# A change to a kernel

A Trainium2 kernel in Tile. Each change is traced through the code before it is run; then its result is given, and at the end why.

## The inputs

From the reference program:

~~~python
D_MODEL = 1024
BATCH = 1
SEQ = 2048
DEPTH = 1
D_MIX = D_MODEL
A_HEADS = 4
A_HEAD_DIM = 128
A_WIDTH = A_HEADS * A_HEAD_DIM
SGU_CHUNK = 128
B_HEADS = 4
B_HEAD_V = 128
B_HEAD_K = 64
B_WIDTH_V = B_HEADS * B_HEAD_V
B_WIDTH_K = B_HEADS * B_HEAD_K
GATE_RANK = 16
GATE_TAU = 16.0
GLA_CHUNK = 64
OFF_U = 0
OFF_V = OFF_U + A_WIDTH
OFF_Q = OFF_V + A_WIDTH
OFF_K = OFF_Q + B_WIDTH_K
OFF_BV = OFF_K + B_WIDTH_K
OFF_G = OFF_BV + B_WIDTH_V
OFF_LR = OFF_G + B_WIDTH_V
D_IN = OFF_LR + GATE_RANK
D_FF = 2816
CONV_K = 3
EPS = 1e-6
kernel_name = "hybrid_sgu_gla_convffn_block"
_first_inputs = setup_inputs
_narrow_inputs = setup_inputs
~~~

The reference program's inputs, by name, type and shape:

~~~text
x: float32 [1, 2048, 1024]
norm_mix_pre: float32 [1, 1024]
w_in: float32 [1, 1024, 2576]
sgu_ln_g: float32 [1, 512]
sgu_ln_b: float32 [1, 512]
sgu_w_s: float32 [1, 4, 128, 128]
sgu_b: float32 [1, 4, 128]
gla_w_gk: float32 [1, 16, 256]
gla_b_gk: float32 [1, 256]
gla_norm_g: float32 [1, 128]
w_out: float32 [1, 1024, 1024]
norm_mix_post: float32 [1, 1024]
norm_ffn_pre: float32 [1, 1024]
w_up: float32 [1, 1024, 5632]
conv_w: float32 [1, 3, 5632]
conv_b: float32 [1, 5632]
w_down: float32 [1, 2816, 1024]
norm_ffn_post: float32 [1, 1024]
~~~

## The kernel

This version passes the check below.

~~~python
from contextlib import ExitStack
import concourse.bass as bass
from concourse import mybir
from concourse.masks import make_identity
from concourse._compat import with_exitstack
F32 = mybir.dt.float32
F32R = mybir.dt.float32r
BF16 = mybir.dt.bfloat16
U32 = mybir.dt.uint32
AF = mybir.ActivationFunctionType
ALU = mybir.AluOpType
AX = mybir.AxisListType
PSUM = bass.MemoryType.PSUM
DRAM = bass.MemoryType.DRAM
P = 128
D = 1024
S = 2048
KT = D // P
T = 512
NB = S // T
TT = T // P
NH = 4
EPS = 1e-6
DFF = 2816
NPAIR = DFF // P
LEVELS = (64, 32, 16, 8, 4, 2, 1)
GROUPS = ((0, 6), (6, 12), (12, 18), (18, 22))
TAU = 16.0
@with_exitstack
def layer_kernel(ctx, tc, x, w_ch, w_gl, w_tk, w_o, w_up, w_dn, w_gk, wsT, cols, conv, rows, sgub,
                 lvl, tri, sel, out):
    nc = tc.nc
    V, A, G, PE = nc.vector, nc.scalar, nc.gpsimd, nc.tensor
    const = ctx.enter_context(tc.tile_pool(name="const", bufs=1))
    com = ctx.enter_context(tc.tile_pool(name="com", bufs=2))
    pp = ctx.enter_context(tc.tile_pool(name="pp", bufs=4, space=PSUM))
    dram = ctx.enter_context(tc.tile_pool(name="dram", bufs=1, space=DRAM))
    def bank(name, acc=False):
        return pp.tile([P, 512], F32, tag="acc" if acc else "ps", name=name)
    mix_d = [dram.tile([T, D], F32, tag=f"mix{b}", name=f"mix{b}") for b in range(NB)]
    ident = const.tile([P, P], F32, name="ident")
    make_identity(nc, ident)
    col_sb = const.tile([P, 32], F32, name="col_sb")
    nc.scalar.dma_start(out=col_sb, in_=cols)
    c_pre, c_ffn = col_sb[:, 0:8], col_sb[:, 8:16]
    c_lng, c_gk, c_gn = col_sb[:, 16:20], col_sb[:, 20:22], col_sb[:, 22:23]
    mhalf = const.tile([P, 8], F32, name="mhalf")
    V.memset(mhalf, -0.5)
    def split_lo(eng, lo, full, hi):
        eng.tensor_tensor(out=lo, in0=full, in1=hi.bitcast(F32), op=ALU.subtract)
    wcount = [0]
    def weight(src, n, name, eng=None):
        raw = com.tile([P, 1056], F32, tag="wraw", name=f"r{name}", bufs=2)
        nc.sync.dma_start(out=raw[:, :n], in_=src)
        hi = com.tile([P, 1056], F32R, tag="whi", name=f"h{name}", bufs=3)
        lo = com.tile([P, 1056], F32R, tag="wlo", name=f"l{name}", bufs=3)
        A.copy(out=hi[:, :n], in_=raw[:, :n])
        wcount[0] += 1
        split_lo(G if wcount[0] % 2 else V, lo[:, :n], raw[:, :n], hi[:, :n])
        return hi, lo
    def rstd_of(ms, n, inv, name):
        r = com.tile([P, 8], F32, tag="rstd", name=name, bufs=8)
        V.tensor_scalar(out=r[:, :n], in0=ms, scalar1=inv, scalar2=EPS, op0=ALU.mult, op1=ALU.add)
        G.tensor_tensor(out=r[:, :n], in0=r[:, :n], in1=mhalf[:, :n], op=ALU.pow)
        return r
    def sumsq(src, name):
        junk = com.tile([P, D], BF16, tag="junk", name=f"j{name}", bufs=1)
        ss = com.tile([P, 1], F32, tag="ss", name=f"s{name}", bufs=8)
        A.activation(out=junk, in_=src, func=AF.Square, accum_out=ss)
        return ss
    def to_channels(xt, gcol, name):
        hi, lo = [], []
        for kt in range(KT):
            ps = bank(f"{name}t{kt}")
            for t in range(TT):
                PE.transpose(out=ps[:, t * P:(t + 1) * P], in_=xt[t][:, kt * P:(kt + 1) * P],
                             identity=ident)
            a = com.tile([P, T], F32R, tag="hhi", name=f"{name}hi{kt}", bufs=KT)
            b = com.tile([P, T], F32R, tag="hlo", name=f"{name}lo{kt}", bufs=KT)
            A.activation(out=a, in_=ps, func=AF.Identity, scale=gcol[:, kt:kt + 1])
            V.scalar_tensor_tensor(out=b, in0=ps, scalar=gcol[:, kt:kt + 1], in1=a.bitcast(F32),
                                   op0=ALU.mult, op1=ALU.subtract)
            hi.append(a)
            lo.append(b)
        return hi, lo
    def chan_mm(ps, hi, lo, hh, hl, m=P):
        for kt in range(KT):
            sl = slice(kt * m, (kt + 1) * m)
            PE.matmul(ps, lhsT=hi[:, sl], rhs=hh[kt], start=(kt == 0), stop=False)
            PE.matmul(ps, lhsT=hi[:, sl], rhs=hl[kt], start=False, stop=False)
            PE.matmul(ps, lhsT=lo[:, sl], rhs=hh[kt], start=False, stop=(kt == KT - 1))
    def token_steps(srcs, kper, n, hh, hl, name, done):
        nk = kper * len(srcs)
        ps = [bank(f"{name}a{t}", acc=True) for t in range(TT)]
        for i, src in enumerate(srcs):
            hi, lo = weight(src, kper * n, f"{name}w{i}")
            for t in range(TT):
                for j in range(kper):
                    kt = i * kper + j
                    a = hh[kt][:, t * P:(t + 1) * P]
                    b = hl[kt][:, t * P:(t + 1) * P]
                    sl = slice(j * n, (j + 1) * n)
                    PE.matmul(ps[t][:, :n], lhsT=a, rhs=hi[:, sl], start=(kt == 0), stop=False)
                    PE.matmul(ps[t][:, :n], lhsT=a, rhs=lo[:, sl], start=False, stop=False)
                    PE.matmul(ps[t][:, :n], lhsT=b, rhs=hi[:, sl], start=False, stop=(kt == nk - 1))
                if i == len(srcs) - 1:
                    done(t, ps[t])
            yield
    def run(steps):
        for _ in steps:
            pass
    def weave(main, side, ratio):
        side = iter(side)
        due = 0.0
        for _ in main:
            due += ratio
            while due >= 1.0:
                next(side, None)
                due -= 1.0
        run(side)
    def mix_phase(mp, late):
        one = mp.enter_context(tc.tile_pool(name="one", bufs=1))
        w1 = mp.enter_context(tc.tile_pool(name="w1", bufs=2))
        wg_sb = one.tile([16, 256], F32, name="wg_sb")
        nc.scalar.dma_start(out=wg_sb, in_=w_gk)
        sel_sb = one.tile([P, 2], F32, name="sel_sb")
        nc.scalar.dma_start(out=sel_sb, in_=sel)
        lvl_sb = one.tile([P, len(LEVELS) * 64], U32, name="lvl_sb")
        nc.scalar.dma_start(out=lvl_sb, in_=lvl)
        ws_sb = one.tile([P, NH, P], F32, name="ws_sb")
        nc.scalar.dma_start(out=ws_sb, in_=wsT)
        tri_sb = one.tile([P, P], F32, name="tri_sb")
        nc.scalar.dma_start(out=tri_sb, in_=tri)
        ch_sb = one.tile([P, NH, P], F32, name="ch_sb")
        nc.scalar.dma_start(out=ch_sb, in_=sgub.partition_broadcast(P))
        def sgu_consts():
            lnb = w1.tile([P, 512], F32, tag="u", name="lnb")
            nc.scalar.dma_start(out=lnb, in_=rows[2, 0:512].partition_broadcast(P))
            V.tensor_tensor(out=ws_sb, in0=ws_sb, in1=tri_sb.unsqueeze(1).to_broadcast([P, NH, P]),
                            op=ALU.mult)
            ps = bank("chps")
            for h in range(NH):
                PE.matmul(ps[:, h * P:(h + 1) * P], lhsT=lnb[:, h * P:(h + 1) * P], rhs=ws_sb[:, h, :],
                          start=True, stop=True)
            V.tensor_tensor(out=ch_sb, in0=ch_sb, in1=ps.rearrange("p (h t) -> p h t", h=NH), op=ALU.add)
        ones = one.tile([P, P], F32, name="ones")
        V.memset(ones, 1.0)
        state = one.tile([P, 2, 256], F32, name="state")
        V.memset(state, 0.0)
        attn = []
        for i in range(2):
            t = one.tile([P, 2, 2, 2, P], F32, name=f"attn{i}")
            G.memset(t, 0.0)
            attn.append(t)
        klow = []
        for i in range(2):
            t = one.tile([P, 2, 256], F32, name=f"klow{i}")
            G.memset(t, 0.0)
            klow.append(t)
        def mix_in(b, prev):
            n = f"b{b}"
            xt = []
            for t in range(TT):
                xa = com.tile([P, D], F32, tag="xin", name=f"{n}x{t}", bufs=4)
                r0 = b * T + t * P
                nc.sync.dma_start(out=xa, in_=x[r0:r0 + P, :])
                ss = sumsq(xa, f"{n}x{t}")
                r = rstd_of(ss, 1, 1.0 / D, f"{n}r{t}")
                V.tensor_scalar(out=xa, in0=xa, scalar1=r[:, 0:1], scalar2=None, op0=ALU.mult)
                xt.append(xa)
            hh, hl = to_channels(xt, c_pre, n)
            lrT_ps = bank(f"{n}lrT")
            lr = w1.tile([P, TT, 16], F32, tag="lr", name=f"{n}lr", bufs=1)
            vb = [w1.tile([P, 512], F32, tag="vb", name=f"{n}vb{t}", bufs=4) for t in range(TT)]
            def evac_lr(t, ps):
                V.tensor_copy(out=lr[:, t, :], in_=ps[:, 0:16])
                A.copy(out=vb[t][:, 0:248], in_=ps[:, 16:264])
            run(token_steps([w_gl[0, i] for i in range(2)], 4, 264, hh, hl, f"{n}g0", evac_lr))
            for t in range(TT):
                PE.transpose(out=lrT_ps[0:16, t * P:(t + 1) * P], in_=lr[:, t, :], identity=ident)
            lrT = w1.tile([16, T], F32, tag="z", name=f"{n}lrT", bufs=1)
            V.tensor_copy(out=lrT, in_=lrT_ps[0:16, :])
            cum = w1.tile([P, 2, T], F32, tag="cum", name=f"{n}cum", bufs=1)
            for ht in range(2):
                zp = bank(f"{n}z{ht}")
                PE.matmul(zp, lhsT=wg_sb[:, ht * P:(ht + 1) * P], rhs=lrT, start=True, stop=True)
                e = w1.tile([P, T], F32, tag="lv", name=f"{n}ze{ht}", bufs=4)
                m = w1.tile([P, T], F32, tag="lv", name=f"{n}zm{ht}", bufs=4)
                A.activation(out=e, in_=zp, func=AF.Abs, bias=c_gk[:, ht:ht + 1])
                V.tensor_scalar(out=m, in0=zp, scalar1=c_gk[:, ht:ht + 1], scalar2=0.0,
                                op0=ALU.add, op1=ALU.min)
                A.activation(out=e, in_=e, func=AF.Exp, scale=-1.0)
                A.activation(out=e, in_=e, func=AF.Ln, bias=1.0)
                V.tensor_tensor(out=m, in0=m, in1=e, op=ALU.subtract)
                for c in range(TT):
                    cs = slice(c * P, (c + 1) * P)
                    V.tensor_tensor_scan(out=cum[:, ht, cs], data0=ones, data1=m[:, cs], initial=0.0,
                                         op0=ALU.mult, op1=ALU.add)
            qT = w1.tile([P, 2, T], F32, tag="qT", name=f"{n}q", bufs=1)
            kT = w1.tile([P, 2, T], F32, tag="kT", name=f"{n}k", bufs=1)
            for i in range(4):
                hi, lo = weight(w_ch[i], D, f"{n}qk{i}")
                ps = bank(f"{n}qk{i}")
                chan_mm(ps, hi, lo, hh, hl)
                if i < 2:
                    A.activation(out=qT[:, i, :], in_=ps, func=AF.Copy, scale=0.125)
                else:
                    A.copy(out=kT[:, i - 2, :], in_=ps)
            run(token_steps([w_gl[1, i] for i in range(2)], 4, 264, hh, hl, f"{n}g1",
                            lambda t, ps: A.copy(out=vb[t][:, 248:512], in_=ps[:, 0:264])))
            oh = [late.tile([P, T], F32R, tag="ohi", name=f"{n}oh{h}", bufs=4) for h in range(NH)]
            ol = [late.tile([P, T], F32R, tag="olo", name=f"{n}ol{h}", bufs=4) for h in range(NH)]
            ohb = late.tile([P, NH, T], F32R, tag="ohb", name=f"{n}ohb", bufs=1)
            olb = late.tile([P, NH, T], F32R, tag="olb", name=f"{n}olb", bufs=1)
            sg = [w1.tile([P, 512], F32, tag="sg", name=f"{n}sg{t}", bufs=4) for t in range(TT)]
            if b == 0:
                sgu_consts()
            def side():
                if prev is not None:
                    yield from mix_out(b - 1, *prev)
                def gate(t, ps):
                    A.activation(out=sg[t], in_=ps, func=AF.Abs)
                    A.activation(out=sg[t], in_=sg[t], func=AF.Exp, scale=-1.0)
                    A.activation(out=sg[t], in_=sg[t], func=AF.Ln, bias=1.0)
                    V.scalar_tensor_tensor(out=sg[t], in0=ps, scalar=0.0, in1=sg[t], op0=ALU.min,
                                           op1=ALU.subtract)
                    A.activation(out=sg[t], in_=sg[t], func=AF.Exp)
                    V.tensor_tensor(out=sg[t], in0=sg[t], in1=ps, op=ALU.mult)
                yield from token_steps([w_tk[0, i] for i in range(4)], 2, 512, hh, hl, f"{n}g", gate)
                va = [w1.tile([P, 512], F32, tag="va", name=f"{n}va{t}", bufs=4) for t in range(TT)]
                def norm_va(t, ps):
                    v = va[t]
                    A.activation(out=v, in_=ps, func=AF.Gelu)
                    st = w1.tile([P, 6], F32, tag="bns", name=f"{n}st{t}", bufs=4)
                    mv = w1.tile([P, 2], F32, tag="bna", name=f"{n}mv{t}", bufs=4)
                    V.bn_stats(out=st, in_=v)
                    V.bn_aggr(out=mv, in_=st)
                    r = rstd_of(mv[:, 1:2], 1, 1.0, f"{n}lr{t}")
                    V.tensor_scalar(out=v, in0=v, scalar1=mv[:, 0:1], scalar2=r[:, 0:1],
                                    op0=ALU.subtract, op1=ALU.mult)
                yield from token_steps([w_tk[1, i] for i in range(4)], 2, 512, hh, hl, f"{n}va", norm_va)
                for h in range(NH):
                    hi, lo = weight(w_ch[4 + h], D, f"{n}u{h}")
                    ps = bank(f"{n}u{h}")
                    chan_mm(ps, hi, lo, hh, hl)
                    u = w1.tile([P, T], F32, tag="u", name=f"{n}u{h}")
                    A.activation(out=u, in_=ps, func=AF.Gelu)
                    zp = bank(f"{n}sz{h}")
                    for t in range(TT):
                        PE.matmul(zp[:, t * P:(t + 1) * P], lhsT=va[t][:, h * P:(h + 1) * P],
                                  rhs=ws_sb[:, h, :], start=True, stop=True)
                    z = w1.tile([P, T], F32, tag="z", name=f"{n}zs{h}", bufs=1)
                    V.scalar_tensor_tensor(out=z.rearrange("p (c t) -> p c t", c=TT),
                                           in0=zp.rearrange("p (c t) -> p c t", c=TT),
                                           scalar=c_lng[:, h:h + 1],
                                           in1=ch_sb[:, h:h + 1, :].to_broadcast([P, TT, P]),
                                           op0=ALU.mult, op1=ALU.add)
                    V.tensor_tensor(out=z, in0=z, in1=u, op=ALU.mult)
                    A.copy(out=oh[h], in_=z)
                    split_lo(V, ol[h], z, oh[h])
                    yield
            def main():
                for hb in range(2):
                    yield from gla_half(b, hb, cum, qT, kT, vb, sg, ohb, olb, state, attn[hb], klow,
                                        lvl_sb, sel_sb, w1)
            weave(main(), side(), 1.5 if prev is not None else 0.8)
            return oh + [ohb[:, h, :] for h in range(NH)], ol + [olb[:, h, :] for h in range(NH)]
        def mix_out(b, oh, ol):
            n = f"b{b}"
            for half in range(2):
                def evac(t, ps):
                    m = late.tile([P, 512], F32, tag="mo", name=f"{n}mo{t}", bufs=2)
                    if t % 2:
                        V.tensor_copy(out=m, in_=ps)
                    else:
                        A.copy(out=m, in_=ps)
                    nc.scalar.dma_start(out=mix_d[b][t * P:(t + 1) * P, half * 512:(half + 1) * 512],
                                        in_=m)
                yield from token_steps([w_o[half, i] for i in range(4)], 2, 512, oh, ol,
                                       f"{n}mx{half}", evac)
        prev = None
        for b in range(NB):
            prev = mix_in(b, prev)
        return mix_out(NB - 1, *prev)
    def gla_half(b, hb, cum, qT, kT, vb, sg, ohb, olb, state, attn, klow, lvl_sb, sel_sb, w1):
        n = f"b{b}h{hb}"
        tok = slice(hb * 256, (hb + 1) * 256)
        B, q, k = cum[:, :, tok], qT[:, :, tok], kT[:, :, tok]
        eb = w1.tile([P, 2, 256], F32, tag="eb", name=f"{n}eb", bufs=1)
        A.activation(out=eb, in_=B, func=AF.Exp, scale=1.0 / TAU)
        last = w1.tile([P, 2, 2], F32, tag="last", name=f"{n}last")
        V.tensor_copy(out=last, in_=eb.rearrange("p a (c t) -> p a c t", c=2)[:, :, :, P - 1])
        V.tensor_tensor(out=eb, in0=eb, in1=q, op=ALU.mult)
        B4 = B.rearrange("p a (c t) -> p a c t", c=2)
        kd = w1.tile([P, 2, 256], F32, tag="lv", name=f"{n}kd", bufs=4)
        V.tensor_tensor(out=kd.rearrange("p a (c t) -> p a c t", c=2),
                        in0=B4[:, :, :, P - 1:P].to_broadcast([P, 2, 2, P]), in1=B4, op=ALU.subtract)
        A.activation(out=kd, in_=kd, func=AF.Exp, scale=1.0 / TAU)
        V.tensor_tensor(out=kd, in0=kd, in1=k, op=ALU.mult)
        kps = bank(f"{n}kps")
        for c in range(2):
            for ht in range(2):
                o = (c * 2 + ht) * P
                PE.transpose(out=kps[:, o:o + P], in_=kd[:, ht, c * P:(c + 1) * P], identity=ident)
        kdec = w1.tile([P, 512], F32, tag="kdec", name=f"{n}kdec", bufs=1)
        A.copy(out=kdec, in_=kps)
        qk = w1.tile([P, 2, 256], F32, tag="lv", name=f"{n}qk", bufs=4)
        V.tensor_tensor(out=qk, in0=q, in1=k, op=ALU.mult)
        dps = bank(f"{n}dps")
        for c in range(2):
            for ht in range(2):
                o = c * 4 + ht * 2
                PE.matmul(dps[:, o:o + 2], lhsT=qk[:, ht, c * P:(c + 1) * P], rhs=sel_sb,
                          start=True, stop=True)
        dg = w1.tile([P, 8], F32, tag="dg", name=f"{n}dg")
        V.tensor_copy(out=dg, in_=dps[:, 0:8])
        yield
        for li, s in enumerate(LEVELS):
            g = 256 // (2 * s)
            gc = P // (2 * s)
            def view(ap):
                return ap.rearrange("p a (g two s) -> p a g two s", two=2, s=s)
            Bv = view(B)
            e = w1.tile([P, 2, 256], F32, tag="lv", name=f"{n}e{s}", bufs=4)
            ev = view(e)
            ref = Bv[:, :, :, 0, s - 1:s].to_broadcast([P, 2, g, s])
            V.tensor_tensor(out=ev[:, :, :, 1, :], in0=Bv[:, :, :, 1, :], in1=ref, op=ALU.subtract)
            V.tensor_tensor(out=ev[:, :, :, 0, :], in0=ref, in1=Bv[:, :, :, 0, :], op=ALU.subtract)
            A.activation(out=e, in_=e, func=AF.Exp, scale=1.0 / TAU)
            qu = w1.tile([P, 2, P], F32, tag="qu", name=f"{n}qu{s}", bufs=2)
            V.tensor_tensor(out=qu.rearrange("p a (g s) -> p a g s", s=s), in0=view(q)[:, :, :, 1, :],
                            in1=ev[:, :, :, 1, :], op=ALU.mult)
            kl = klow[li % 2]
            V.tensor_tensor(out=view(kl)[:, :, :, 0, :], in0=view(k)[:, :, :, 0, :],
                            in1=ev[:, :, :, 0, :], op=ALU.mult)
            mk = lvl_sb[:, li * 64:(li + 1) * 64].rearrange("p (g s) -> p g s", s=s)
            pss = [bank(f"{n}lv{s}{par}") for par in range(2)]
            for c in range(2):
                for ht in range(2):
                    for par in range(2):
                        r = slice(par * 64, par * 64 + 64)
                        o = (c * 2 + ht) * 64
                        PE.matmul(pss[par][:, o:o + 64], lhsT=kl[r, ht, c * P:(c + 1) * P],
                                  rhs=qu[r, ht, c * 64:(c + 1) * 64], start=True, stop=True)
            for par in range(2):
                av = attn[:, par].rearrange("p c a (g two s) -> p (c a) g two s", two=2, s=s)
                V.copy_predicated(out=av[:, :, :, 1, :], mask=mk.unsqueeze(1).to_broadcast([P, 4, gc, s]),
                                  data=pss[par][:, 0:256].rearrange("p (x g s) -> p x g s", x=4, s=s))
            yield
        os = []
        for c in range(2):
            t = hb * 2 + c
            ops = bank(f"{n}o{c}")
            for ht in range(2):
                PE.matmul(ops[:, ht * 256:(ht + 1) * 256], lhsT=eb[:, ht, c * P:(c + 1) * P],
                          rhs=state[:, ht, :], start=True, stop=False)
                for par in range(2):
                    h = ht * 2 + par
                    hs = slice(h * P, (h + 1) * P)
                    PE.matmul(ops[:, hs], lhsT=attn[:, par, c, ht, :], rhs=vb[t][:, hs],
                              start=False, stop=(par == 1))
            sps = bank(f"{n}s{c}")
            for h in range(NH):
                r = slice((h % 2) * 64, (h % 2) * 64 + 64)
                o = c * 256 + h * 64
                PE.matmul(sps[r, (h // 2) * P:(h // 2 + 1) * P], lhsT=kdec[:, o:o + 64],
                          rhs=vb[t][:, h * P:(h + 1) * P], start=True, stop=True)
            for h in range(NH):
                ht, r = h // 2, slice((h % 2) * 64, (h % 2) * 64 + 64)
                st = state[r, ht, (h % 2) * P:(h % 2 + 1) * P]
                V.scalar_tensor_tensor(out=st, in0=st, scalar=last[r, ht, c:c + 1],
                                       in1=sps[r, ht * P:(ht + 1) * P], op0=ALU.mult, op1=ALU.add)
            o = w1.tile([P, 512], F32, tag="o", name=f"{n}os{c}")
            for h in range(NH):
                hs = slice(h * P, (h + 1) * P)
                V.scalar_tensor_tensor(out=o[:, hs], in0=vb[t][:, hs],
                                       scalar=dg[:, c * 4 + h:c * 4 + h + 1], in1=ops[:, hs],
                                       op0=ALU.mult, op1=ALU.add)
            os.append(o)
            yield
        for c in range(2):
            t = hb * 2 + c
            o = os[c]
            sq = w1.tile([P, P], BF16, tag="sq", name=f"{n}sq{c}", bufs=1)
            ss = w1.tile([P, 4], F32, tag="os", name=f"{n}oss{c}")
            for h in range(NH):
                A.activation(out=sq, in_=o[:, h * P:(h + 1) * P], func=AF.Square,
                             accum_out=ss[:, h:h + 1])
            rr = rstd_of(ss, 4, 1.0 / P, f"{n}orr{c}")
            for h in range(NH):
                hs = slice(h * P, (h + 1) * P)
                V.scalar_tensor_tensor(out=o[:, hs], in0=o[:, hs], scalar=rr[:, h:h + 1],
                                       in1=sg[t][:, hs], op0=ALU.mult, op1=ALU.mult)
            yield
        for c in range(2):
            t = hb * 2 + c
            tp = bank(f"{n}ot{c}")
            for h in range(NH):
                hs = slice(h * P, (h + 1) * P)
                PE.transpose(out=tp[:, hs], in_=os[c][:, hs], identity=ident)
            tsl = slice(t * P, (t + 1) * P)
            tp3 = tp.rearrange("p (h t) -> p h t", h=NH)
            A.activation(out=ohb[:, :, tsl], in_=tp3, func=AF.Identity, scale=c_gn)
            V.scalar_tensor_tensor(out=olb[:, :, tsl], in0=tp3, scalar=c_gn,
                                   in1=ohb[:, :, tsl].bitcast(F32), op0=ALU.mult, op1=ALU.subtract)
        yield
    def ffn_phase(fp, mix_rest, late):
        w2 = fp.enter_context(tc.tile_pool(name="w2", bufs=2))
        gpost = w2.tile([P, D], F32, name="gpost", bufs=1)
        gfin = w2.tile([P, D], F32, name="gfin", bufs=1)
        nc.scalar.dma_start(out=gpost, in_=rows[0].partition_broadcast(P))
        nc.scalar.dma_start(out=gfin, in_=rows[1].partition_broadcast(P))
        cv = w2.tile([P, 44, 4], F32, name="cv", bufs=1)
        nc.scalar.dma_start(out=cv, in_=conv)
        halo = w2.tile([P, 44, 2], F32, name="halo", bufs=1)
        V.memset(halo, 0.0)
        def conv_tile(ps, i, y):
            def w(j):
                return cv[:, i, j:j + 1]
            A.activation(out=y, in_=ps, func=AF.Identity, scale=w(2), bias=w(3))
            V.scalar_tensor_tensor(out=y[:, 1:T], in0=ps[:, 0:T - 1], scalar=w(1), in1=y[:, 1:T],
                                   op0=ALU.mult, op1=ALU.add)
            V.scalar_tensor_tensor(out=y[:, 2:T], in0=ps[:, 0:T - 2], scalar=w(0), in1=y[:, 2:T],
                                   op0=ALU.mult, op1=ALU.add)
            V.scalar_tensor_tensor(out=y[:, 0:1], in0=halo[:, i, 1:2], scalar=w(1), in1=y[:, 0:1],
                                   op0=ALU.mult, op1=ALU.add)
            V.scalar_tensor_tensor(out=y[:, 0:2], in0=halo[:, i, :], scalar=w(0), in1=y[:, 0:2],
                                   op0=ALU.mult, op1=ALU.add)
            V.tensor_copy(out=halo[:, i, :], in_=ps[:, T - 2:T])
        def prologue(b):
            n = f"f{b}"
            x1, xt = [], []
            for t in range(TT):
                xa = w2.tile([P, D], F32, tag="x1", name=f"{n}x{t}", bufs=8)
                r0 = b * T + t * P
                nc.sync.dma_start(out=xa, in_=x[r0:r0 + P, :])
                m = com.tile([P, D], F32, tag="xin", name=f"{n}m{t}", bufs=4)
                nc.sync.dma_start(out=m, in_=mix_d[b][t * P:(t + 1) * P, :])
                ss = sumsq(m, f"{n}m{t}")
                r = rstd_of(ss, 1, 1.0 / D, f"{n}mr{t}")
                V.scalar_tensor_tensor(out=m, in0=m, scalar=r[:, 0:1], in1=gpost, op0=ALU.mult,
                                       op1=ALU.mult)
                V.tensor_tensor(out=xa, in0=xa, in1=m, op=ALU.add)
                ss = sumsq(xa, f"{n}x{t}")
                r = rstd_of(ss, 1, 1.0 / D, f"{n}xr{t}")
                xs = m
                V.tensor_scalar(out=xs, in0=xa, scalar1=r[:, 0:1], scalar2=None, op0=ALU.mult)
                x1.append(xa)
                xt.append(xs)
            return x1, xt
        ahead = prologue(0)
        hT = to_channels(ahead[1], c_ffn, "f0")
        run(mix_rest)
        late.close()
        w3 = fp.enter_context(tc.tile_pool(name="w3", bufs=2, side="right"))
        for b in range(NB):
            n = f"f{b}"
            x1, (hh, hl) = ahead[0], hT
            acc = [w3.tile([P, D], F32, tag="acc", name=f"{n}acc{t}", bufs=4) for t in range(TT)]
            for gi, (j0, j1) in enumerate(GROUPS):
                fh, fl = [], []
                for j in range(j0, j1):
                    ys = []
                    for part, i in ((0, j), (1, j + NPAIR)):
                        hi, lo = weight(w_up[i], D, f"{n}u{i}")
                        ps = bank(f"{n}u{i}")
                        chan_mm(ps, hi, lo, hh, hl)
                        y = w2.tile([P, T], F32, tag=f"y{part}", name=f"{n}y{i}", bufs=2)
                        conv_tile(ps, i, y)
                        ys.append(y)
                    A.activation(out=ys[0], in_=ys[0], func=AF.Gelu_apprx_tanh)
                    V.tensor_tensor(out=ys[0], in0=ys[0], in1=ys[1], op=ALU.mult)
                    a = w3.tile([P, T], F32R, tag="fhi", name=f"{n}fh{j}", bufs=8)
                    l = w3.tile([P, T], F32R, tag="flo", name=f"{n}fl{j}", bufs=8)
                    A.copy(out=a, in_=ys[0])
                    split_lo(V, l, ys[0], a)
                    fh.append(a)
                    fl.append(l)
                if gi == len(GROUPS) - 2 and b + 1 < NB:
                    ahead = prologue(b + 1)
                if gi == len(GROUPS) - 1 and b + 1 < NB:
                    hT = to_channels(ahead[1], c_ffn, f"f{b + 1}")
                for half in range(2):
                    hs = slice(half * 512, (half + 1) * 512)
                    def add(t, ps):
                        if gi == 0:
                            A.copy(out=acc[t][:, hs], in_=ps)
                        else:
                            V.tensor_tensor(out=acc[t][:, hs], in0=acc[t][:, hs], in1=ps, op=ALU.add)
                    run(token_steps([w_dn[half, (j0 + 2 * i) // 2] for i in range((j1 - j0) // 2)], 2,
                                    512, fh, fl, f"{n}d{gi}{half}", add))
            for t in range(TT):
                ss = sumsq(acc[t], f"{n}o{t}")
                r = rstd_of(ss, 1, 1.0 / D, f"{n}or{t}")
                V.scalar_tensor_tensor(out=acc[t], in0=acc[t], scalar=r[:, 0:1], in1=gfin,
                                       op0=ALU.mult, op1=ALU.mult)
                G.tensor_tensor(out=acc[t], in0=acc[t], in1=x1[t], op=ALU.add)
                r0 = b * T + t * P
                nc.scalar.dma_start(out=out[r0:r0 + P, :], in_=acc[t])
    fp = ctx.enter_context(ExitStack())
    late = ExitStack()
    lp = late.enter_context(tc.tile_pool(name="late", bufs=2, side="right"))
    with ExitStack() as mp:
        rest = mix_phase(mp, lp)
    ffn_phase(fp, rest, late)
def _arrays(inp):
    import numpy as np
    def c(a):
        return np.ascontiguousarray(a)
    f = {k: np.asarray(v)[0] for k, v in inp.items()}
    w_in = f["w_in"]
    def chan(w, starts):
        return np.stack([w[:, s:s + P].reshape(-1, P, P).transpose(1, 0, 2).reshape(P, -1)
                         for s in starts])
    def tok(w, per):
        k, n = w.shape
        return w.reshape(k // (P * per), per, P, n).transpose(0, 2, 1, 3).reshape(k // (P * per), P, per * n)
    gl = np.concatenate([w_in[:, 2560:2576], w_in[:, 1536:2048]], axis=1)
    cols = np.zeros((P, 32), np.float32)
    cols[:, 0:8] = f["norm_mix_pre"].reshape(8, P).T
    cols[:, 8:16] = f["norm_ffn_pre"].reshape(8, P).T
    cols[:, 16:20] = f["sgu_ln_g"].reshape(4, P).T
    cols[:, 20:22] = f["gla_b_gk"].reshape(2, P).T
    cols[:, 22:23] = f["gla_norm_g"].reshape(1, P).T
    conv = np.concatenate([f["conv_w"], f["conv_b"][None]], axis=0)
    rows = np.zeros((3, D), np.float32)
    rows[0] = f["norm_mix_post"]
    rows[1] = f["norm_ffn_post"]
    rows[2, :512] = f["sgu_ln_b"]
    lvl = np.zeros((P, len(LEVELS), 64), np.uint32)
    for li, s in enumerate(LEVELS):
        for i in range(64):
            g = i // s
            lvl[g * 2 * s:g * 2 * s + s, li, i] = 1
    sel = np.zeros((P, 2), np.float32)
    sel[:64, 0] = 1.0
    sel[64:, 1] = 1.0
    return {
        "x": f["x"],
        "w_ch": chan(w_in, [1024, 1152, 1280, 1408, 0, 128, 256, 384]),
        "w_gl": np.stack([tok(gl[:, 0:264], 4), tok(gl[:, 264:528], 4)]),
        "w_tk": np.stack([tok(w_in[:, 2048:2560], 2), tok(w_in[:, 512:1024], 2)]),
        "w_o": np.stack([tok(f["w_out"][:, :512], 2), tok(f["w_out"][:, 512:], 2)]),
        "w_up": chan(f["w_up"], [i * P for i in range(44)]),
        "w_dn": np.stack([tok(f["w_down"][:, :512], 2), tok(f["w_down"][:, 512:], 2)]),
        "w_gk": f["gla_w_gk"],
        "wsT": f["sgu_w_s"].transpose(2, 0, 1),
        "cols": cols,
        "conv": conv.reshape(4, 44, P).transpose(2, 1, 0),
        "rows": rows,
        "sgub": f["sgu_b"],
        "lvl": lvl.reshape(P, -1),
        "tri": np.triu(np.ones((P, P), np.float32)),
        "sel": sel,
    }
def kernel(**inputs):
    import numpy as np
    import concourse.bacc as bacc
    import concourse.tile as tile
    from concourse.bass_utils import run_bass_kernel_spmd
    nc = bacc.Bacc("TRN2", target_bir_lowering=False, num_devices=1)
    arrays, args = {}, []
    for name, a in _arrays(inputs).items():
        a = np.ascontiguousarray(a)
        arrays["in_" + name] = a
        args.append(nc.dram_tensor("in_" + name, a.shape, mybir.dt.from_np(a.dtype),
                                   kind="ExternalInput").ap())
    args.append(nc.dram_tensor("out_0", (S, D), F32, kind="ExternalOutput").ap())
    with tile.TileContext(nc) as tc:
        layer_kernel(tc, *args)
    r = run_bass_kernel_spmd(nc, [arrays], core_ids=[0])
    return r.results[0]["out_0"].reshape(1, S, D)
~~~

## The check

Each version is built for the chip and then run in the instruction-level simulator with its race detector on. The run must end, and the outputs must be finite and agree with the reference within bounds. A version can fail by a data race, a semaphore race, a deadlock, NaN or inf, wrong values, a read of memory that it has not written, or a refusal by the build. The simulator fills memory that was never written with NaN and refuses most reads of bytes that still belong to an earlier tile. Tile gives a tile its slot at its first write; tiles of one tag take their slots in the order in which the code first writes them, while other ready work may be reordered; a deadlock over slots is found when the kernel is built. The race detector takes semaphore waits and drains, with what follows from them, as order. Queue order serves between TensorE's matmuls and transposes, except in the row-tile case below; on another engine it does not order a compute instruction's write after an earlier compute instruction's read, whatever the distance. It also counts as data races, when nothing orders them, two engines on one PSUM bank and 32-partition quadrant, reads included; two matmuls from different row tiles of one tiling mode into one bank and quadrant; and two Pool instructions in which different Q7 cores both read or both write the same 16 partitions, the cores being counted from each operand's start partition. A wait on an engine's compute instruction covers its earlier compute instructions. Most reads of SBUF or PSUM bytes last written under another tensor's name are refused, padding included.

## Change 1, to the kernel above

~~~diff
--- before.py
+++ after.py
@@ -149,9 +149,14 @@
         V.memset(state, 0.0)
         attn = []
         for i in range(2):
-            t = one.tile([P, 2, 2, 2, P], F32, name=f"attn{i}")
+            t = one.tile([P, 2, NH, P], F32, name=f"attn{i}")
             G.memset(t, 0.0)
             attn.append(t)
+        qup = []
+        for i in range(2):
+            t = one.tile([P, 2, 2, P], F32, name=f"qup{i}")
+            G.memset(t, 0.0)
+            qup.append(t)
         klow = []
         for i in range(2):
             t = one.tile([P, 2, 256], F32, name=f"klow{i}")
@@ -181,6 +186,7 @@
             lrT = w1.tile([16, T], F32, tag="z", name=f"{n}lrT", bufs=1)
             V.tensor_copy(out=lrT, in_=lrT_ps[0:16, :])
             cum = w1.tile([P, 2, T], F32, tag="cum", name=f"{n}cum", bufs=1)
+            ms, es = [], []
             for ht in range(2):
                 zp = bank(f"{n}z{ht}")
                 PE.matmul(zp, lhsT=wg_sb[:, ht * P:(ht + 1) * P], rhs=lrT, start=True, stop=True)
@@ -190,12 +196,16 @@
                 V.tensor_scalar(out=m, in0=zp, scalar1=c_gk[:, ht:ht + 1], scalar2=0.0,
                                 op0=ALU.add, op1=ALU.min)
                 A.activation(out=e, in_=e, func=AF.Exp, scale=-1.0)
-                A.activation(out=e, in_=e, func=AF.Ln, bias=1.0)
-                V.tensor_tensor(out=m, in0=m, in1=e, op=ALU.subtract)
+                ms.append(m)
+                es.append(e)
+            for ht in range(2):
+                A.activation(out=es[ht], in_=es[ht], func=AF.Ln, bias=1.0)
+            for ht in range(2):
+                V.tensor_tensor(out=ms[ht], in0=ms[ht], in1=es[ht], op=ALU.subtract)
                 for c in range(TT):
                     cs = slice(c * P, (c + 1) * P)
-                    V.tensor_tensor_scan(out=cum[:, ht, cs], data0=ones, data1=m[:, cs], initial=0.0,
-                                         op0=ALU.mult, op1=ALU.add)
+                    V.tensor_tensor_scan(out=cum[:, ht, cs], data0=ones, data1=ms[ht][:, cs],
+                                         initial=0.0, op0=ALU.mult, op1=ALU.add)
             qT = w1.tile([P, 2, T], F32, tag="qT", name=f"{n}q", bufs=1)
             kT = w1.tile([P, 2, T], F32, tag="kT", name=f"{n}k", bufs=1)
             for i in range(4):
@@ -206,8 +216,8 @@
                     A.activation(out=qT[:, i, :], in_=ps, func=AF.Copy, scale=0.125)
                 else:
                     A.copy(out=kT[:, i - 2, :], in_=ps)
-            run(token_steps([w_gl[1, i] for i in range(2)], 4, 264, hh, hl, f"{n}g1",
-                            lambda t, ps: A.copy(out=vb[t][:, 248:512], in_=ps[:, 0:264])))
+            def evac_v(t, ps):
+                A.copy(out=vb[t][:, 248:512], in_=ps[:, 0:264])
             oh = [late.tile([P, T], F32R, tag="ohi", name=f"{n}oh{h}", bufs=4) for h in range(NH)]
             ol = [late.tile([P, T], F32R, tag="olo", name=f"{n}ol{h}", bufs=4) for h in range(NH)]
             ohb = late.tile([P, NH, T], F32R, tag="ohb", name=f"{n}ohb", bufs=1)
@@ -216,17 +226,12 @@
             if b == 0:
                 sgu_consts()
             def side():
+                def gate(t, ps):
+                    A.activation(out=sg[t], in_=ps, func=AF.Silu)
+                yield from token_steps([w_gl[1, i] for i in range(2)], 4, 264, hh, hl, f"{n}g1", evac_v)
+                yield from token_steps([w_tk[0, i] for i in range(4)], 2, 512, hh, hl, f"{n}g", gate)
                 if prev is not None:
                     yield from mix_out(b - 1, *prev)
-                def gate(t, ps):
-                    A.activation(out=sg[t], in_=ps, func=AF.Abs)
-                    A.activation(out=sg[t], in_=sg[t], func=AF.Exp, scale=-1.0)
-                    A.activation(out=sg[t], in_=sg[t], func=AF.Ln, bias=1.0)
-                    V.scalar_tensor_tensor(out=sg[t], in0=ps, scalar=0.0, in1=sg[t], op0=ALU.min,
-                                           op1=ALU.subtract)
-                    A.activation(out=sg[t], in_=sg[t], func=AF.Exp)
-                    V.tensor_tensor(out=sg[t], in0=sg[t], in1=ps, op=ALU.mult)
-                yield from token_steps([w_tk[0, i] for i in range(4)], 2, 512, hh, hl, f"{n}g", gate)
                 va = [w1.tile([P, 512], F32, tag="va", name=f"{n}va{t}", bufs=4) for t in range(TT)]
                 def norm_va(t, ps):
                     v = va[t]
@@ -260,10 +265,13 @@
                     split_lo(V, ol[h], z, oh[h])
                     yield
             def main():
+                pend = []
                 for hb in range(2):
-                    yield from gla_half(b, hb, cum, qT, kT, vb, sg, ohb, olb, state, attn[hb], klow,
-                                        lvl_sb, sel_sb, w1)
-            weave(main(), side(), 1.5 if prev is not None else 0.8)
+                    yield from gla_half(b, hb, cum, qT, kT, vb, sg, ohb, olb, state, attn[hb], klow, qup,
+                                        lvl_sb, sel_sb, w1, pend)
+                pend.pop()()
+                yield
+            weave(main(), side(), 0.85 if prev is not None else 0.6)
             return oh + [ohb[:, h, :] for h in range(NH)], ol + [olb[:, h, :] for h in range(NH)]
         def mix_out(b, oh, ol):
             n = f"b{b}"
@@ -282,7 +290,7 @@
         for b in range(NB):
             prev = mix_in(b, prev)
         return mix_out(NB - 1, *prev)
-    def gla_half(b, hb, cum, qT, kT, vb, sg, ohb, olb, state, attn, klow, lvl_sb, sel_sb, w1):
+    def gla_half(b, hb, cum, qT, kT, vb, sg, ohb, olb, state, attn, klow, qup, lvl_sb, sel_sb, w1, pend):
         n = f"b{b}h{hb}"
         tok = slice(hb * 256, (hb + 1) * 256)
         B, q, k = cum[:, :, tok], qT[:, :, tok], kT[:, :, tok]
@@ -316,6 +324,9 @@
         V.tensor_copy(out=dg, in_=dps[:, 0:8])
         yield
         for li, s in enumerate(LEVELS):
+            if li == 4 and pend:
+                pend.pop()()
+                yield
             g = 256 // (2 * s)
             gc = P // (2 * s)
             def view(ap):
@@ -327,25 +338,25 @@
             V.tensor_tensor(out=ev[:, :, :, 1, :], in0=Bv[:, :, :, 1, :], in1=ref, op=ALU.subtract)
             V.tensor_tensor(out=ev[:, :, :, 0, :], in0=ref, in1=Bv[:, :, :, 0, :], op=ALU.subtract)
             A.activation(out=e, in_=e, func=AF.Exp, scale=1.0 / TAU)
-            qu = w1.tile([P, 2, P], F32, tag="qu", name=f"{n}qu{s}", bufs=2)
-            V.tensor_tensor(out=qu.rearrange("p a (g s) -> p a g s", s=s), in0=view(q)[:, :, :, 1, :],
-                            in1=ev[:, :, :, 1, :], op=ALU.mult)
+            qu = qup[li % 2]
+            for par in range(2):
+                r = slice(par * 64, par * 64 + 64)
+                (G if par else V).tensor_tensor(
+                    out=qu[r, :, par, :].rearrange("p a (g s) -> p a g s", s=s),
+                    in0=view(q)[r, :, :, 1, :], in1=ev[r, :, :, 1, :], op=ALU.mult)
             kl = klow[li % 2]
             V.tensor_tensor(out=view(kl)[:, :, :, 0, :], in0=view(k)[:, :, :, 0, :],
                             in1=ev[:, :, :, 0, :], op=ALU.mult)
             mk = lvl_sb[:, li * 64:(li + 1) * 64].rearrange("p (g s) -> p g s", s=s)
-            pss = [bank(f"{n}lv{s}{par}") for par in range(2)]
+            ps = bank(f"{n}lv{s}")
             for c in range(2):
                 for ht in range(2):
-                    for par in range(2):
-                        r = slice(par * 64, par * 64 + 64)
-                        o = (c * 2 + ht) * 64
-                        PE.matmul(pss[par][:, o:o + 64], lhsT=kl[r, ht, c * P:(c + 1) * P],
-                                  rhs=qu[r, ht, c * 64:(c + 1) * 64], start=True, stop=True)
-            for par in range(2):
-                av = attn[:, par].rearrange("p c a (g two s) -> p (c a) g two s", two=2, s=s)
-                V.copy_predicated(out=av[:, :, :, 1, :], mask=mk.unsqueeze(1).to_broadcast([P, 4, gc, s]),
-                                  data=pss[par][:, 0:256].rearrange("p (x g s) -> p x g s", x=4, s=s))
+                    o = (c * 2 + ht) * P
+                    PE.matmul(ps[:, o:o + P], lhsT=kl[:, ht, c * P:(c + 1) * P],
+                              rhs=qu[:, ht, :, c * 64:(c + 1) * 64], start=True, stop=True)
+            av = attn.rearrange("p c h (g two s) -> p (c h) g two s", two=2, s=s)
+            V.copy_predicated(out=av[:, :, :, 1, :], mask=mk.unsqueeze(1).to_broadcast([P, 8, gc, s]),
+                              data=ps.rearrange("p (x g s) -> p x g s", x=8, s=s))
             yield
         os = []
         for c in range(2):
@@ -357,7 +368,7 @@
                 for par in range(2):
                     h = ht * 2 + par
                     hs = slice(h * P, (h + 1) * P)
-                    PE.matmul(ops[:, hs], lhsT=attn[:, par, c, ht, :], rhs=vb[t][:, hs],
+                    PE.matmul(ops[:, hs], lhsT=attn[:, c, h, :], rhs=vb[t][:, hs],
                               start=False, stop=(par == 1))
             sps = bank(f"{n}s{c}")
             for h in range(NH):
@@ -392,18 +403,19 @@
                 V.scalar_tensor_tensor(out=o[:, hs], in0=o[:, hs], scalar=rr[:, h:h + 1],
                                        in1=sg[t][:, hs], op0=ALU.mult, op1=ALU.mult)
             yield
-        for c in range(2):
-            t = hb * 2 + c
-            tp = bank(f"{n}ot{c}")
-            for h in range(NH):
-                hs = slice(h * P, (h + 1) * P)
-                PE.transpose(out=tp[:, hs], in_=os[c][:, hs], identity=ident)
-            tsl = slice(t * P, (t + 1) * P)
-            tp3 = tp.rearrange("p (h t) -> p h t", h=NH)
-            A.activation(out=ohb[:, :, tsl], in_=tp3, func=AF.Identity, scale=c_gn)
-            V.scalar_tensor_tensor(out=olb[:, :, tsl], in0=tp3, scalar=c_gn,
-                                   in1=ohb[:, :, tsl].bitcast(F32), op0=ALU.mult, op1=ALU.subtract)
-        yield
+        def finish():
+            for c in range(2):
+                t = hb * 2 + c
+                tp = bank(f"{n}ot{c}")
+                for h in range(NH):
+                    hs = slice(h * P, (h + 1) * P)
+                    PE.transpose(out=tp[:, hs], in_=os[c][:, hs], identity=ident)
+                tsl = slice(t * P, (t + 1) * P)
+                tp3 = tp.rearrange("p (h t) -> p h t", h=NH)
+                A.activation(out=ohb[:, :, tsl], in_=tp3, func=AF.Identity, scale=c_gn)
+                V.scalar_tensor_tensor(out=olb[:, :, tsl], in0=tp3, scalar=c_gn,
+                                       in1=ohb[:, :, tsl].bitcast(F32), op0=ALU.mult, op1=ALU.subtract)
+        pend.append(finish)
     def ffn_phase(fp, mix_rest, late):
         w2 = fp.enter_context(tc.tile_pool(name="w2", bufs=2))
         gpost = w2.tile([P, D], F32, name="gpost", bufs=1)
~~~

### Trace

1. Hunks in order.
- `attn` becomes `[P, 2, NH, P]`, the same 512 columns. New `qup0/1` are `[P, 2, 2, P]` F32, zeroed on Pool (2 KiB per partition each).
- The `cum` loop is split into Exp, then Ln, then subtract and scan, with lists `ms` and `es` (tag `lv`, 4 slots).
- The second `w_gl` pass (`evac_v`, writes `vb[t][:, 248:512]`) moves from before the weave into `side()`.
- `gate` becomes one Silu into `sg[t]`; `mix_out` moves after `gate`.
- `main()` gains `pend`; the ratios become 0.85, or 0.6 when `prev` is None.
- In the levels, `qu` is a `qup` tile written in halves by V and G. One bank replaces two, with K=128 matmuls of 128 columns, and there is one `copy_predicated`.
- `attn` is indexed `[:, c, h, :]`. The transposes become the deferred `finish()`.

2. Scores layout. `kl[:, ht, ...]` spans both heads of a pair on 128 partitions. `qu[:, ht, :, c*64:(c+1)*64]` is 2 x 64 columns. Column group `par` is nonzero only on rows `par*64..par*64+63`, because the writes go to `qu[r, :, par, :]` and the memset zeroes the rest. So output column `par*64+i` holds head `ht*2+par` alone. Offset `o = (c*2+ht)*128` runs 0, 128, 256, 384, filling the 512-column bank. Read as x=8, x equals `c*4 + ht*2 + par`, which is `(c h)` in `attn`. At s=64, gc=1 and each x has 1 x 64; at s=1, gc=64 and s=1. Shapes agree, and the later read `attn[:, c, h, :]` matches.

3. Bank use. Each of the four matmuls has `start=True` on disjoint columns, and none accumulates, so clearing bits over the bank loses nothing. All use full rows, so no different row tiles meet. The V read follows through Tile's bank dependencies.

4. `cum` split. Four `lv` tiles, e0 m0 e1 m1, are live at once, and the tag has 4 slots. No fifth is first written before the subtracts; `kd` comes after. Ln is in place on `es[ht]`, and the scan reads `ms[ht]`. The values are unchanged.

5. Silu. The old chain computes ps times exp(min(ps,0) - ln(1+exp(-|ps|))), which is ps times sigmoid(ps). Silu is the same function, and the Trainium skill's ScalarE page lists it among the activation functions.

6. Pool half write. For par=1, `G.tensor_tensor` reads `q` and `ev` on partitions 64..127 and writes `qu` there, all SBUF, so it is legal. Question: do different Q7 cores meet on those partitions? The check counts cores from the operand's start, so cores 0-3 serve 64..127 here. In `G.memset(t, 0.0)` and in the full-width `split_lo` on G, cores 4-7 serve them. The memset and this write share bytes, so Tile sees a dependency there. Against an unrelated `split_lo` on G, no data dependency is printed. This stays a possible data race that depends on which waits happen to lie between; it is not settled by the lines.

7. `vb` in the weave at b=0. `side` yields after each source: steps 1 and 2 are the `w_gl[1]` pass, and `evac_v` is called in step 2. `main` yields once after `dg` and once per level, 8 in all, before the `ops` matmuls and `vb[t][:, hs]`. At 0.6 per yield about 4 side steps have run by then, more than 2. Closed for `vb`.

8. `sg` in the weave at b=0. Steps 3 to 6 are the four sources of `gate`; `if i == len(srcs) - 1: done(t, ps[t])` writes `sg[t]` only in step 6. The reader is `in1=sg[t][:, hs]` in the norm stage. For hb=0 `pend` is empty, so `if li == 4 and pend` adds no yield. Yields before that read: 1 + 7 + 2 (the two `os` chunks) = 10. Question: do six side steps run within ten yields? In exact arithmetic 10 x 0.6 = 6.0, with no margin, so the float loop has to be run.

9. `due` in doubles, 0.6 being 0.59999999999999998.
- Yield 1: 0.6, none.
- Yield 2: 1.2, step 1, leaving 0.19999999999999996.
- Yield 3: 0.79999999999999993, none.
- Yield 4: 1.3999999999999999, step 2, leaving 0.39999999999999991.
- Yield 5: 0.99999999999999989, below 1.0, so `while due >= 1.0` does not fire.
- Yield 6: 1.5999999999999999, step 3, leaving 0.59999999999999987.
- Yield 7: just under 1.2, step 4, leaving at most 0.19999999999999996.
- Yield 8: at most 0.79999999999999993, none.
- Yield 9: about 1.4, step 5, leaving at most 0.39999999999999991.
- Yield 10: at most 0.99999999999999989, none.

Five side steps have run. The norm stage of c=0 then emits `V.scalar_tensor_tensor(... in1=sg[t][:, hs] ...)` with t=0, while `gate` has not been called. Step 6 comes only after yield 11.

10. Who else writes `sg[0]` at b=0? Its only writer is `gate`; the list comprehension only calls `w1.tile`. The slot comes at the first write, and this is block 0, so no earlier tile of the tag exists. The read therefore precedes, in traced order, every write of that tile; dependencies order the later Silu after the read and cannot supply the value. The old ratio 0.8 gave about 8 steps for a gate needing 4, so the margin was lost with the two added steps and the smaller ratio.

11. Later blocks: 0.85 x 10 gives 8 steps, more than 6, so `sg` and `vb` are written in time there. `mix_out` now runs after `gate`, still reading the previous block's `oh`, `ol` and `ohb`. It starts after six side steps, and its 8 steps precede the u-stage writes of `oh`. The first `finish` of the new block writes `ohb` at li=4 of hb=1: yields before it are 12 (hb=0) + 1 + 4 = 17, so 0.85 x 17 gives 14 steps, exactly 2 + 4 + 8. With 14.45 due the float margin is ample, so all old `ohb` reads are emitted first.

12. Weighing. The read of `sg[0]` in block 0 before any write is certain on every schedule, as it is fixed by traced order. The Pool core overlap is only possible. The forecast is a read of memory never written; the build may raise it on a tile that has no slot.

Verdict before the run: it reads memory that it has not written, or goes out of bounds (chance of passing: 4 in 100).

### Result

The version read memory that it had not written, or went out of bounds.

~~~text
RuntimeError: Attempt to read data for sbuf tensor b0sg0_523 (id: 96) accessed memory that's uninitialized
~~~

## Trying a fix

Steps 8 to 10 found this fault. The message names `b0sg0_523`: `b0` is block 0 and `sg0` is `sg[0]`, read through `in1=sg[t][:, hs]`. The ratio 0.6 supplies five side steps where `gate` needs six. The repair restores 0.8 there.

~~~diff
--- before.py
+++ after.py
@@ -272,5 +272,5 @@
                 pend.pop()()
                 yield
-            weave(main(), side(), 0.85 if prev is not None else 0.6)
+            weave(main(), side(), 0.85 if prev is not None else 0.8)
             return oh + [ohb[:, h, :] for h in range(NH)], ol + [olb[:, h, :] for h in range(NH)]
         def mix_out(b, oh, ol):
~~~

At 0.8, eight yields bring 6.4 due, so side step 6 writes all four `sg` tiles two yields before the first norm read. `vb` is complete by yield 3. No tile is added, and later blocks keep 0.85. The main risk is the fault that step 6 left open: the Pool half write at partition 64 uses cores 0-3 where full-width Pool work uses cores 4-7. Without a wait between them a data race shows next. Chance of passing: 42 in 100.

The patched version passed the check.

The pass confirms that step 6 of `side()` now precedes the norm's read and that nothing hidden behind the fault fails the check; the patched version was not run on a chip. The patch cures the fault and gives up only block 0's smaller ratio. Moving the `gate` steps ahead of the `w_gl[1]` steps at 0.6 would not serve: `evac_v` would then run in side step 6, after yield 11, while `vb[t][:, hs]` is read after yield 8, when four side steps have run. The forecast's data race did not show, which clears the Pool write only for this check.

## Why change 1 failed

The deciding rule is in the code and the message: a read emitted before a tile's first write has no producer to wait for, and a later write cannot supply it. Before the change, `gate` needed only four side steps and the ratio of 0.8 supplied them well before the norm. A chip (not run) would be harmed too, scaling the first 128 tokens by leftover SBUF bytes.

The trace in hindsight. Steps 8 to 10 decided it, and they hold: ten yields before the read, six side steps needed, five run once 0.6 is added in doubles.

Step 1 has a false count: `attn` has 1024 columns per partition before and after (2 x 2 x 2 x 128 and 2 x 4 x 128), not 512. The size is unchanged, as the step says, and nothing later rests on the number.

Step 12's hedge that the build might raise the error is settled: the message is a `RuntimeError` on a read of uninitialized SBUF data. Step 6 left the Pool half write of `qu` open. The patched version keeps that line and the detector accepted it there, which settles nothing about the chip.

To carry over. When work moves into a generator woven by a fractional ratio, count the yields before each consumer against the steps its producer needs, and add the ratio up in floating point wherever the exact product equals the need.
